# A change to a kernel

A Trainium2 kernel in Tile. Each change is traced through the code before it is run; then its result is given, and at the end why.

## The inputs

From the reference program:

~~~python
D_MODEL = 1024
BATCH = 1
SEQ = 1024
DEPTH = 1
HEAD_DIM = 64
ATTN_HEADS = 8
RWKV_HEADS = 8
ATTN_WIDTH = ATTN_HEADS * HEAD_DIM
RWKV_WIDTH = RWKV_HEADS * HEAD_DIM
MIX_WIDTH = ATTN_WIDTH + RWKV_WIDTH
DECAY_LORA = 64
ICLR_LORA = 64
GATE_LORA = 128
RWKV_COLS = 3 * RWKV_WIDTH + DECAY_LORA + ICLR_LORA + GATE_LORA
IN_COLS = 3 * ATTN_WIDTH + RWKV_COLS
DILATED_PATTERNS = ((128, 1), (512, 4), (2048, 16))
ATTN_BLOCK = 128
D_FF = -(-8 * D_MODEL // (3 * 256)) * 256
NORM_EPS = 1e-6
LNX_EPS = 64e-5
kernel_name = 'hymba_dilated_attn_rwkv7_swiglu'
_first_inputs = setup_inputs
_narrow_inputs = setup_inputs
~~~

The reference program's inputs, by name, type and shape:

~~~text
x: float32 [1, 1024, 1024]
norm1_g: float32 [1, 1024]
w_in: float32 [1, 1024, 3328]
q_norm_g: float32 [1, 64]
k_norm_g: float32 [1, 64]
attn_out_g: float32 [1, 512]
rwkv_mu: float32 [1, 1792]
w0: float32 [1, 512]
w2: float32 [1, 64, 512]
a0: float32 [1, 512]
a2: float32 [1, 64, 512]
g2: float32 [1, 128, 512]
k_k: float32 [1, 512]
k_a: float32 [1, 512]
r_k: float32 [1, 8, 64]
lnx_g: float32 [1, 512]
lnx_b: float32 [1, 512]
w_out: float32 [1, 1024, 1024]
norm2_g: float32 [1, 1024]
w_gate: float32 [1, 1024, 2816]
w_up: float32 [1, 1024, 2816]
w_down: float32 [1, 2816, 1024]
~~~

## The kernel

This version passes the check below. Parts that the changes do not touch are left out, as marked.

~~~python
import math
from contextlib import ExitStack
import concourse.bass as bass
import concourse.tile as tile
from concourse import mybir
from concourse._compat import with_exitstack
F32 = mybir.dt.float32
F32R = mybir.dt.float32r
AF = mybir.ActivationFunctionType
ALU = mybir.AluOpType
AX = mybir.AxisListType
PSUM = bass.MemoryType.PSUM
DRAM = bass.MemoryType.DRAM
S = 1024
D = 1024
KT = 8
DFF = 2816
NFF = DFF // 128
# ... lines 19 to 25 stand in the diff
NVAL = 3
NPT = 4
GLAT = 5
HOLD = {"DVE": 200}
PASSES = 2
LATER = 1
GPOOL = 3
# ... lines 33 to 38 stand in the diff
NFIX = C_MASK
LAG = {"PE": 200, "ACT": 145, "DVE": 140, "POOL": 65, "SP": 900}
OWN = {"PE": 0, "ACT": 100, "DVE": 130, "POOL": 95, "SP": 900}
def bc(ap, shape):
    return ap.broadcast_to(shape)
class Op:
    def __init__(self, eng, name, fn, a, k):
        self.eng, self.name, self.fn, self.a, self.k = eng, name, fn, a, k
class Lane:
    def __init__(self, kind, eng):
        self.kind, self.eng = kind, eng
    def __getattr__(self, name):
        fn = getattr(self.eng, name)
        return lambda *a, **k: Op(self.kind, name, fn, a, k)
class Wait:
    def __init__(self, *marks):
        self.marks = marks
class Mark:
    def __init__(self, mark):
        self.mark = mark
class Get:
    def __init__(self, kind="bank", n=None):
        self.kind, self.n = kind, n
class Free:
    def __init__(self, tag, kind="bank"):
        self.tag, self.kind = tag, kind
# ... lines 65 to 67 left out
class Flow:
    def __init__(self):
        self.now, self.clk, self.marks, self.streams = 0.0, {}, {}, []
        self.slots, self.keys, self.count, self.shared = {}, {}, {}, set()
        self.free, self.weights = {}, 0.0
    def tile(self, pool, shape, dtype, name, tag=None, bufs=1):
        tag = tag or name
        t = pool.tile(shape, dtype, name=name, tag=tag, bufs=bufs)
        n = self.count.get((id(pool), tag), 0)
        self.count[id(pool), tag] = n + 1
        self.keys[t.tensor.name] = id(pool), tag, n % bufs
        return t
    def add(self, rank, gen):
        s = Stream(gen, rank)
        s.t = self.now
        self.streams.append(s)
        self.streams.sort(key=lambda s: s.rank)
        return s
    def scan(self, op):
# ... lines 87 to 91 left out
        args = [("out" if i == 0 else "in", v) for i, v in enumerate(op.a)] + list(op.k.items())
# ... lines 93 to 98 left out
        if op.eng == "PE":
            if op.name == "transpose":
                op.cost, op.m = 110, 128
            else:
                n, m, k = size(op.k["out"]), size(op.k["lhsT"]), op.k["lhsT"].shape[0]
                passes = 1 if op.k["lhsT"].dtype != F32 else PASSES if max(m, k) <= 64 else 4
                op.cost, op.m = 0.4167 * n * passes + 3, m
        elif op.eng == "SP":
            op.cost = 0
            op.bytes = 4 * max(size(v) * v.shape[0] for k, v in aps)
        elif op.eng == "POOL":
            op.cost = (280 if op.k.get("op") == ALU.pow else 100) + 93 * ptr + n * (168 if op.k.get("op") == ALU.pow else
                                            {"tensor_tensor": 2.15, "tensor_copy": 3.4}.get(op.name, 1.1))
        elif op.eng == "ACT":
# ... lines 113 to 115 left out
    def advance(self, s):
        while s.head is None and not s.done:
# ... lines 118 to 125 left out
            elif isinstance(s.head, Free):
# ... lines 127 to 130 left out
    def ready(self, s):
# ... lines 132 to 136 left out
        if isinstance(op, Get):
            t, n = sorted(self.free[op.kind].values()), op.n or 1
            return t[n - 1] if len(t) >= n else None
        r = self.clk.get(op.eng, 0.0)
        if op.eng == "SP":
            r = max(r, self.clk.get("queues", 0.0) - 3000)
        for keys, which in ((op.rd, 0), (op.wr, 0), (op.wr, 1)):
            for k in keys:
                if k in self.slots:
                    for e, t in self.slots[k][which].items():
                        if e != op.eng or (e == "SP" and (keys is op.rd or which)):
                            r = max(r, t + LAG[e] + (60 if op.eng == "PE" else 0))
# ... lines 149 to 151 left out
    def issue(self, s, r):
# ... lines 153 to 156 left out
        if isinstance(op, Get):
            free = self.free[op.kind]
            s.gift = sorted(free, key=free.get)[:op.n or 1]
# ... lines 160 to 165 left out
        if op.eng == "SP":
# ... lines 167 to 169 left out
        else:
            if op.eng == "PE":
                start = max(start, self.weights + 0.833 * op.m)
                self.weights = start
            self.clk[op.eng] = end = start + op.cost
        for keys, which in ((op.rd, 1), (op.wr, 0)):
            for k in keys:
                self.slots.setdefault(k, ({}, {}))[which][op.eng] = end
        s.t = end + (LAG["SP"] if op.eng == "SP" else 0)
# ... lines 179 to 181 left out
    def run(self, until):
        while True:
            best = None
            for s in self.streams:
                self.advance(s)
            held = {}
            for s in self.streams:
                if s.done:
                    continue
                r = self.ready(s)
                if r is None:
                    continue
                if isinstance(s.head, Op):
                    eng = s.head.eng
                    if eng in held and max(r, self.now) + s.head.cost > held[eng]:
                        continue
                    if eng in HOLD and s.rank == 3.1 and self.now < r <= self.now + HOLD[eng]:
                        held[eng] = min(r, held.get(eng, r))
                if best is None or r < best[0]:
                    best = r, s
                    if r <= self.now:
                        break
            self.streams = [s for s in self.streams if not s.done]
            if all(s.done for s in until):
                return
            assert best, [(s.gen.__name__, s.head.marks) for s in self.streams if isinstance(s.head, Wait)]
            self.now = max(self.now, best[0])
            self.issue(best[1], best[0])
@with_exitstack
def hymba_kernel(ctx: ExitStack, tc: tile.TileContext, x, w_in, w2a2, g2, w_out, w_gate, w_up,
                 w_down, vecs, norm1_g, norm2_g, attn_out_g, lnx_g, lnx_b, cst, tab, out):
    nc = tc.nc
    ctx.enter_context(tc.manual_schedule())
    flow = Flow()
    ACT, DVE, POOL = Lane("ACT", nc.scalar), Lane("DVE", nc.vector), Lane("POOL", nc.gpsimd)
    PE, SP = Lane("PE", nc.tensor), Lane("SP", nc.sync)
    T = flow.tile
    const = ctx.enter_context(tc.tile_pool(name="const", bufs=1))
    psum = ctx.enter_context(tc.tile_pool(name="psum", bufs=1, space=PSUM))
    dram = ctx.enter_context(tc.tile_pool(name="dram", bufs=1, space=DRAM))
    flow.shared.add(id(psum))
    flow.free["bank"] = {f"bank{i}": 0.0 for i in range(4)}
    def bank(tag):
        return T(psum, [128, 512], F32, tag)
    cs = const.tile([128, NFIX], F32, name="cs")
    vc = const.tile([128, NV], F32, name="vc")
    ident = cs[:, C_ID:C_ID + 128]
    nhalf = const.tile([128, 16], F32, name="nhalf")
    omm = const.tile([128, 14], F32, name="omm")
    w0h = const.tile([128, 8], F32, name="w0h")
    kah = const.tile([128, 8], F32, name="kah")
    def col(i):
        return vc[:, i:i + 1]
    q_d = [dram.tile([512, S], F32, name=f"q{p}_d") for p in "hl"]
    k_d = [dram.tile([512, S], F32, name=f"k{p}_d") for p in "hl"]
# ... lines 237 to 242 stand in the diff
        yield ACT.activation(hi, src, AF.Copy)
        yield eng.tensor_tensor(out=lo, in0=src, in1=hi.bitcast(F32), op=ALU.subtract)
    def passes(hi_a, lo_a, hi_b, lo_b):
        return ((hi_a, hi_b), (hi_a, lo_b), (lo_a, hi_b))
    def transposes(ps, src, n=4):
        for j in range(n):
            yield PE.transpose(out=ps[:, j * 128:(j + 1) * 128], in_=src[:, j * 128:(j + 1) * 128], identity=ident)
    def transpose_split(src, hi, lo, gain=None):
        for g in range(2):
            if gain:
                yield from gain(g)
            tag = yield Get()
            ps = bank(tag)
            yield from transposes(ps, src[:, 512 * g:512 * g + 512])
            n = 4 // len(hi[g])
            for j, (h, l) in enumerate(zip(hi[g], lo[g])):
                yield from split(ps[:, 128 * n * j:128 * n * j + 128 * n].rearrange("p (k t) -> p k t", k=n), h, l)
            yield Free(tag)
    def mm3(out, a, b, asl, bsl, ks=range(KT)):
        n, last = 0, 3 * len(ks) - 1
        for x_, y_ in passes(*a, *b):
            for k in ks:
                yield PE.matmul(out=out, lhsT=x_[:, k, asl], rhs=y_[:, k, bsl], start=(n == 0), stop=(n == last))
                n += 1
    def row_rsqrt(rs, ss, xt, sq):
        yield ACT.activation(sq, xt, AF.Square, accum_out=ss)
        yield POOL.tensor_scalar(out=ss, in0=ss, scalar1=1.0 / D, scalar2=1e-6, op0=ALU.mult, op1=ALU.add)
        yield pow_rsqrt(rs, ss)
    def norm_T(pool, xt, xn, gbc, hi, lo, e):
        rs = T(pool, [128, 1], F32, f"nrs{e}")
        yield from row_rsqrt(rs, T(pool, [128, 1], F32, f"nss{e}"), xt, xn)
        yield DVE.scalar_tensor_tensor(out=xn, in0=xt, scalar=rs[:, 0:1], in1=gbc, op0=ALU.mult, op1=ALU.mult)
        yield from transpose_split(xn, hi, lo)
    px = tc.tile_pool(name="px", bufs=1)
    PX = px.__enter__()
    p1 = tc.tile_pool(name="p1", bufs=1)
    P1 = p1.__enter__()
    def inputs(h, q, n):
        if h:
            return [T(P1, [128, 4, HB], F32R, f"xn1{q}{n}")]
# ... lines 283 to 285 left out
    xin = [[[inputs(h, q, n) for n in "hl"] for q in range(2)] for h in range(2)]
    tc.swap_default_side()
    pr = tc.tile_pool(name="pr", bufs=1)
    PR = pr.__enter__()
    tc.swap_default_side()
    pw = tc.tile_pool(name="pw", bufs=1)
    PW = pw.__enter__()
# ... lines 293 to 299 left out
    Ssets = [[T(PR, [128, 128], F32, f"S{i}{p}") for p in range(2)] for i in range(2)]
# ... lines 301 to 304 left out
    gains = [bank("chain0"), bank("chain1")]
    nrs = PR.tile([128, 8], F32, name="nrs")
    def intake():
        grow = T(PR, [1, D], F32, "grow", tag="kb")
        for i in range(8):
            tag, bufs = ([("M", 3)] * 3 + [("VS", 2)] * 2 + [("ra", 3)] * 3)[i]
            xts[i] = T(PR, [128, D], F32, "xt", tag=tag, bufs=bufs)
# ... lines 312 to 331 left out
    def warm():
        z = T(PR, [128, HB], mybir.dt.bfloat16, "z", tag="kbT", bufs=2)
        yield POOL.memset(z, 0.0)
        ps = bank("mm1")
        for i in range(NWARM):
            yield PE.matmul(out=ps, lhsT=z[:, 0:128], rhs=z, start=(i == 0), stop=(i == NWARM - 1))
    def spread():
        ones = T(PR, [1, 128], F32, "ones", tag="Sp", bufs=2)
        yield POOL.memset(ones, 1.0)
        yield Wait("grow")
        for g in range(2):
            yield PE.matmul(out=gains[g], lhsT=ones, rhs=xts["grow"][:, 512 * g:512 * g + 512], start=True, stop=True)
        yield Mark("gains")
    def prepare():
        yield POOL.memset(nhalf, -0.5)
        yield Wait("vecs")
        yield DVE.tensor_scalar(out=omm, in0=vc[:, V_MU:V_MU + 14], scalar1=-1.0, scalar2=1.0, op0=ALU.mult, op1=ALU.add)
        yield DVE.tensor_scalar(out=w0h, in0=vc[:, V_W0:V_W0 + 8], scalar1=0.5, scalar2=None, op0=ALU.mult)
        yield DVE.tensor_scalar(out=kah[:, 0:4], in0=vc[:, V_KA:V_KA + 4], scalar1=0.5, scalar2=None, op0=ALU.mult)
        yield DVE.tensor_scalar(out=kah[:, 4:8], in0=vc[:, V_KA:V_KA + 4], scalar1=-0.5, scalar2=1.0, op0=ALU.mult, op1=ALU.add)
        for p in Ssets:
            for s in p:
                yield POOL.memset(s, 0.0)
        for t in Rb + Ub:
            yield POOL.memset(t, 0.0)
        for t in Vb:
            yield POOL.memset(t.rearrange("p c t -> p (c t)"), 0.0)
        yield Wait("constants")
        yield Mark("prepared")
    def squares():
        sq = T(PR, [128, D], mybir.dt.bfloat16, "xsq", tag="rx")
        for i in range(8):
            yield Wait(("xin", i), *([("x", 3)] if i >= 4 else []))
            yield from row_rsqrt(nrs[:, i:i + 1], T(PR, [128, 1], F32, "nss", bufs=2), xts[i], sq)
            yield Mark(("rs", i))
    def norms(e):
        for i in range(e, 8, 4):
            h, o = i // 4, 128 * (i % 4)
            xn = xts[i]
            yield Wait(("rs", i), "gains")
            def gain(g):
                xg = xn[:, 512 * g:512 * g + 512]
                yield DVE.scalar_tensor_tensor(out=xg, in0=xg, scalar=nrs[:, i:i + 1], in1=gains[g], op0=ALU.mult, op1=ALU.mult)
            yield from transpose_split(xn, *[[[t[:, :, o:o + 128] for t in xin[h][q][n]] for q in range(2)] for n in range(2)], gain)
# ... lines 376 to 393 left out
    weights, products = {}, {}
# ... lines 395 to 407 left out
    def load_in():
        for n in range(len(turns)):
            for q in range(2):
                yield Wait(("inraw", n, q))
                raw = raws.pop((n, q))
                if 2 * n + q >= 3:
                    yield Wait(("inused", 2 * n + q - 3))
                hi = T(PW, [128, 4, 128], F32R, "inhi", bufs=3)
                lo = T(PW, [128, 4, 128], F32R, "inlo", bufs=3)
# ... lines 417 to 433 stand in the diff
            for a, b in passes(*weights["in", n, q], *xin[h][q]):
                for k in range(4):
                    yield PE.matmul(out=products[u, h][:, c0:c1], lhsT=a[:, k, :], rhs=b[k * len(b) // 4][:, k % (4 // len(b)), c0:c1],
                                    start=(q == 0 and i == 0), stop=(q == 1 and i == 11))
                    i += 1
        users, m = {0: (0, 0)}, 1
        products[0, 0] = bank("mm0")
        for part in range(2):
            yield Wait(*[("x", 2 * part + i) for i in range(2)])
# ... lines 443 to 448 left out
        for n, (u, hs) in enumerate(turns[1:], 1):
            for q in range(2):
                yield Wait(("inw", n, q))
                for h in hs:
                    if q == 0:
                        mm = m % 2
                        yield Wait(*([("taken",) + users[mm]] if mm in users else []), *([("x", i) for i in range(4, 8)] if h else []))
                        products[u, h] = bank(f"mm{mm}")
# ... lines 457 to 463 left out
    def feed(h):
        for u, blk in enumerate(blocks):
            yield Wait(("in", u, h))
            ps = products[u, h]
            yield Wait("prepared", "constants")
            if blk in ("wa", "gl") or blk[0] == "rkv":
                c = 12 if blk == "wa" else 13 if blk == "gl" else blk[1]
                t = {"wa": wa, "gl": gl}[blk][h] if blk in ("wa", "gl") else T(PW, [128, HB], F32, f"stage{h}", bufs=2)
                yield ACT.activation(t, ps, AF.Copy, scale=omm[:, c:c + 1])
# ... lines 473 to 478 left out
                yield Mark(("taken", u, h))
# ... lines 480 to 485 left out
                elif blk == "gl":
                    yield ACT.activation(t, t, AF.Tanh, scale=0.5)
                    yield POOL.tensor_scalar(out=t, in0=t, scalar1=0.5, scalar2=0.5, op0=ALU.mult, op1=ALU.add)
# ... lines 489 to 492 left out
            elif blk[0] == "qk":
                _, which, g = blk
                hs = slice(h * HB, (h + 1) * HB)
# ... lines 496 to 500 left out
                yield ACT.activation(order_(qs), psc, AF.Copy, scale=col((V_QG, V_KG)[which]))
                yield Mark(("taken", u, h))
# ... lines 503 to 505 left out
                rs = T(PW, [128, 8], F32, f"rsf{h}")
                yield pow_rsqrt(rs, sm)
                if which == 0:
                    yield POOL.tensor_scalar(out=rs, in0=rs, scalar1=0.125, scalar2=None, op0=ALU.mult)
                ex = T(PW, [128, 8, 64], F32, f"exf{h}", tag=f"tmpf{h}")
                yield from head_spread(rs, ex)
                tag = yield Get()
                rb = bank(tag)
                yield from transposes(rb, ex.rearrange("p a b -> p (a b)"))
                yield DVE.tensor_tensor(out=qs, in0=qs, in1=rb, op=ALU.mult)
                yield Free(tag)
                qh = T(PW, [128, HB], F32R, f"qh{h}", tag=f"tmpf{h}")
                yield ACT.activation(qh, qs, AF.Copy)
                yield POOL.tensor_tensor(out=qs.bitcast(F32R), in0=qs, in1=qh.bitcast(F32), op=ALU.subtract)
                for i, t in enumerate((qh.bitcast(F32), qs)):
                    yield SP.dma_start((q_d, k_d)[which][i][128 * g:128 * g + 128, hs], t)
                yield Mark(("qk", which, g, h))
            else:
                g = blk[1]
                vf = T(PW, [128, HB], F32, f"vf{h}", tag=f"stage{h}", bufs=2)
                yield ACT.activation(tokens(vf), ps.rearrange("f (j p r) -> f j p r", j=4, r=4), AF.Copy)
                yield Mark(("taken", u, h))
                tag = yield Get()
                pt = bank(tag)
                yield from transposes(pt, vf)
                if (u, h) == turns[-1][0:1] + turns[-1][1]:
                    vo = [T(PW, [128, 2, 2, 2, 64], F32R, f"v{i}{h}", tag=t, bufs=3) for i, t in enumerate(("inhi", "inlo"))]
                else:
                    vo = [T(PW, [128, 2, 2, 2, 64], F32R, f"v{i}{h}", tag=f"stage{h}", bufs=2) for i in range(2)]
                for i, t in enumerate(vo):
                    yield from split(pt[:, 256 * i:256 * i + 256].rearrange("p (j e d) -> p j e d", j=2, e=2), t[:, :, :, 0, :], t[:, :, :, 1, :])
                yield Free(tag)
                for i, t in enumerate(vo):
                    rows = slice(h * HB + 256 * i, h * HB + 256 * i + 256)
                    yield SP.dma_start(v_d[rows, 256 * g:256 * g + 256].rearrange("(j p) c -> p j c", p=128),
# ... lines 541 to 548 left out
    def feature_sums(sm, sq):
        tag = yield Get()
        ps = bank(tag)
        yield from transposes(ps, sq)
        yield DVE.tensor_reduce(out=sm, in_=ps.rearrange("p (a d) -> p a d", d=64), axis=AX.X, op=ALU.add)
        yield Free(tag)
    def head_spread(rs, ex):
        yield ACT.activation(ex, bc(rs.rearrange("p (a b) -> p a b", b=1), [128, 8, 64]), AF.Copy)
    units = {}
    ulist = [(b, h) for b in range(4) for h in range(2)]
    def rt(name, shape, bufs=1, tag=None):
        return T(PR, shape, F32, name, tag=tag, bufs=bufs)
# ... lines 561 to 590 left out
    def keys():
        for n in range(8):
# ... lines 593 to 606 left out
            rs = rt("rs", [128, 8])
# ... lines 608 to 857 left out
    def post():
        def b8(t):
            return bc(t.rearrange("p (a b) -> p a b", b=1), [128, t.shape[1], 64])
        for n in range(8):
# ... lines 862 to 883 left out
            eng = POOL if n < 7 else DVE
            for j0, j1 in [(0, 4)] if n < 7 else [(0, 2), (2, 4)]:
                yield Wait(("chain", n) if j1 == 4 else ("chain half", n))
                Y, s1 = u["Y"][:, j0:j1], u["s1"][:, 2 * j0:2 * j1]
# ... lines 888 to 890 left out
                s2 = rt(f"s2{j0}", [128, 8])[:, 0:ni]
# ... lines 892 to 912 left out
                rows = slice(hf * HB + 128 * j0, hf * HB + 128 * j1)
# ... lines 914 to 926 left out
        for n, (hf, h) in enumerate(visits):
# ... lines 928 to 935 left out
        for n, (hf, h) in enumerate(visits):
# ... lines 937 to 994 left out
    def near(w, h, i0, sb):
        hf, g, e = i0 // 4, h // 2, h % 2
# ... lines 997 to 999 left out
        first = [0 if hf == 0 else 3 if i == 4 else 4 for i in (i0, i0 + 1)]
# ... lines 1001 to 1034 left out
        po, tagO = None, None
# ... lines 1036 to 1038 left out
        for m in range(ng + 1):
# ... lines 1040 to 1048 left out
            if m:
# ... lines 1050 to 1053 left out
                if po is None:
                    tagO = yield Get()
                    po = bank(tagO)
# ... lines 1057 to 1077 left out
        yield DVE.tensor_reduce(out=O[:, i0:i0 + 2, e, :], in_=po[:, 256:512].rearrange("p (t s d) -> p t d s", t=2, s=2), axis=AX.X, op=ALU.add)
        yield Free(tagO)
        if hf:
# ... lines 1081 to 1086 left out
            eng = POOL if g < GPOOL else DVE
# ... lines 1088 to 1093 left out
    def far(w, h, sb):
# ... lines 1095 to 1098 left out
        ps = bank(tag)
# ... lines 1100 to 1110 left out
        yield DVE.tensor_scalar(out=st[:, 0, :], in0=st[:, 0, :], scalar1=-1.0, scalar2=None, op0=ALU.mult)
# ... lines 1112 to 1115 left out
        yield DVE.tensor_tensor(out=bl, in0=bc(st.rearrange("p s (a r) -> p s a r", a=1), [128, 2, 4, 4]),
                                in1=bc(perm[:, 128:132].rearrange("p (b i a) -> p b i a", b=1, a=1), [128, 2, 4, 4]), op=ALU.mult)
        tag = yield Get()
        ps = bank(tag)
# ... lines 1120 to 1122 left out
        yield PE.matmul(out=pq[:, 0:32], lhsT=perm[:, 0:128], rhs=bl.rearrange("p s i r -> p (s i r)"), start=True, stop=True)
# ... lines 1124 to 1130 left out
        slot = yield Get("pt")
        pt = T(PA, [128, 2, 512], F32R, f"pt{slot}")
        yield ACT.activation(pt[:, 0, :], ps, AF.Copy)
        yield DVE.tensor_tensor(out=pt[:, 1, :], in0=ps, in1=pt[:, 0, :].bitcast(F32), op=ALU.subtract)
# ... lines 1135 to 1137 left out
        po = bank(tag2)
# ... lines 1139 to 1144 left out
        po = bank(tag2)
        yield from transposes(po, OT)
        yield DVE.tensor_reduce(out=Of, in_=po.rearrange("p (i s d) -> p i d s", i=4, s=2), axis=AX.X, op=ALU.add)
        yield Free(tag2)
        yield Mark(("values", h, "far"))
    def finish():
        yield SP.dma_start(agb, bc(attn_out_g, [128, 512]))
        parts = []
        for hf in range(2):
            parts += [(g, 4 * hf, 4 * hf + 4) for g in range(3)] + [(3, i, i + 1) for i in range(4 * hf, 4 * hf + 4)]
        for g, i0, i1 in parts:
# ... lines 1156 to 1161 left out
            if g < 3:
                sq = T(PA, [128, 8, 64], F32, "osq")
                yield POOL.tensor_tensor(out=sq, in0=Of, in1=Of, op=ALU.mult)
                yield DVE.tensor_reduce(out=sf, in_=sq, axis=AX.X, op=ALU.add)
            yield POOL.tensor_scalar(out=sf, in0=sf, scalar1=1.0 / 64, scalar2=None, op0=ALU.mult)
# ... lines 1167 to 1171 left out
            eng = POOL if g < 3 else DVE
            yield eng.tensor_tensor(out=Of, in0=Of, in1=bc(ro.rearrange("p (a b) -> p a b", b=1), [128, 2 * ni, 64]), op=ALU.mult)
            yield eng.tensor_tensor(out=Oc, in0=Oc, in1=bc(agb[:, 128 * g:128 * g + 128].rearrange("p (a t) -> p a t", a=1), [128, ni, 128]), op=ALU.mult)
            for i in range(i0, i1):
                yield Mark(("finish", g, i))
    flow.run(rwkv)
    flow.free["bank"].update(chain0=flow.now, chain1=flow.now)
    tc.swap_default_side()
    pr.__exit__(None, None, None)
    pacc = ctx.enter_context(tc.tile_pool(name="pacc", bufs=1, reuse_waits="tile"))
    po_ = tc.tile_pool(name="po", bufs=1, reuse_waits="tile")
# ... lines 1183 to 1185 left out
    acc = [T(pacc, [128, D], F32, f"acc{i}") for i in range(8)]
# ... lines 1187 to 1191 left out
    def fetch_wo():
        for m in range(16):
# ... lines 1194 to 1198 left out
            woraw[n, h] = raw = T(PO, [128, HB], F32, "woraw", bufs=NRAW)
            k = worder[n]
            yield SP.dma_start(raw, w_out[k * 128:(k + 1) * 128, h * HB:(h + 1) * HB])
            yield Mark(("woraw", n, h))
    def load_wo():
        for n, k in enumerate(worder):
            if n == 4:
                yield Wait(("outp", 0, 7))
            wo[k] = [T(PO, [128, D], F32R, f"wo{l}{k % 4}") for l in "hl"]
            for h in range(2):
                hs = slice(h * HB, (h + 1) * HB)
                yield Wait(("woraw", n, h))
                yield from split(woraw[n, h], wo[k][0][:, hs], wo[k][1][:, hs], POOL if n > 3 or h else DVE)
                yield Mark(("wosplit", n, h))
            yield Mark(("wo", k))
    def residual():
        for i in range(8):
            yield Wait(("mixed", 0, i), ("wo", 7))
            yield SP.dma_start(acc[i], x[i * 128:(i + 1) * 128, :])
# ... lines 1218 to 1224 left out
    def mix_T():
        for n, (r, i) in enumerate(steps):
# ... lines 1227 to 1232 left out
            tag = yield Get()
            ps = bank(tag)
            if r == 0:
                yield from transposes(ps, mixes[i], nk)
            else:
                for g in range(nk):
                    yield PE.transpose(out=ps[:, 128 * g:128 * g + 128], in_=outs[g][:, i].rearrange("p e d -> p (e d)"), identity=ident)
            if r == 0:
                yield from split(ps.rearrange("p (k t) -> p k t", k=4), mh, ml)
            else:
                yield from split(ps.rearrange("p (k r t) -> p k r t", k=4, r=4), *[t.rearrange("p k (t r) -> p k r t", r=4) for t in (mh, ml)])
            yield Free(tag)
            mixT[r, i] = mh, ml
            yield Mark(("mixed", r, i))
    def outproj():
        for n, (r, i) in enumerate(steps):
# ... lines 1249 to 1251 left out
            for hf in range(2):
                hs = slice(hf * HB, (hf + 1) * HB)
                if n:
                    yield Wait(("added",) + steps[n - 1] + (hf,))
                tag = yield Get()
                ps = bank(tag)
                sums[r, i, hf] = ps, tag
                m = 0
                for j, k in enumerate(ks):
                    yield Wait(("wo", k))
                    for a, w in ((mh, 0), (mh, 1), (ml, 0)):
                        yield PE.matmul(out=ps, lhsT=a[:, j, :], rhs=wo[k][w][:, hs], start=(m == 0), stop=(m == 3 * len(ks) - 1))
                        m += 1
                yield Mark(("osum", r, i, hf))
            yield Mark(("outp", r, i))
    def add_up():
        for r, i in steps:
            yield Wait(("residual", i))
            for hf in range(2):
                hs = slice(hf * HB, (hf + 1) * HB)
                yield Wait(("osum", r, i, hf))
                ps, tag = sums[r, i, hf]
# ... lines 1274 to 1285 stand in the diff
    flow.run(dense)
    pw.__exit__(None, None, None)
    p1.__exit__(None, None, None)
    flow.free["bank"].update(mm0=flow.now, mm1=flow.now)
    pa = tc.tile_pool(name="pa", bufs=1, reuse_waits="tile")
    PA = pa.__enter__()
    agb = T(PA, [128, 512], F32, "agb")
    perm = PA.tile([128, 132], F32, name="perm")
    stats = [[T(PA, [128, 8, 2], F32, f"{n}{g}") for n in ("den", "so")] for g in range(4)]
    flow.free["pt"] = {n: flow.now for n in range(NPT)}
    flow.free["sb"] = {n: flow.now for n in range(NSB)}
    attn = [flow.add(7.9, finish()), flow.add(7.6, value_load()), flow.add(7.6, tables())]
    attn += [flow.add(8.2 + 0.01 * w, attend(w)) for w in range(NW)]
    def first_round():
        yield Wait(("outp", 0, 7))
    attn.append(flow.add(30, first_round()))
    flow.run(attn)
# ... lines 1303 to 1406 stand in the diff
    import numpy as np
    p = np.arange(128)
    cst = np.zeros((128, NCST), np.float32)
    cst[:, C_ID:C_ID + 128] = np.eye(128)
    s, t = p[:, None] % 64, p[None, :] % 64
    cst[:, C_MASK:C_MASK + 128] = np.where(p[None, :] < 64, s <= t, s < t)
    cst[:, C_SCAN:C_SCAN + HB] = np.arange(HB)[None, :] % LC > 0
    cst[:, C_MERGE:C_MERGE + 32] = (p[:, None] % 32 >= 16) & (np.arange(32)[None, :] < 16)
    i, tt = np.arange(8)[None, :, None], np.arange(16)[None, None, :]
    cst[:, C_UINIT:C_UINIT + 128] = (8 * (p[:, None, None] // 64) + i == tt).reshape(128, 128)
# ... lines 1417 to 1423 left out
    mult = ((d >= 0) & (d <= 128)).astype(np.int64) + ((d >= 0) & (d <= 512) & (d % 4 == 0)) + ((d >= 0) & (d % 16 == 0))
# ... lines 1425 to 1427 left out
def _layout(inputs):
    import numpy as np
    a = {n: np.asarray(v) for n, v in inputs.items()}
    w = {n: a[n][0] for n in ("w_in", "g2", "w_out", "w_gate", "w_up", "w_down")}
# ... lines 1432 to 1440 left out
def kernel(**inputs):
# ... lines 1442 to 1447 left out
    args.append(nc.dram_tensor("out_0_dram", (S, D), F32, kind="ExternalOutput").ap())
# ... lines 1449 to 1451 left out
    return r.results[0]["out_0_dram"].reshape(1, S, D)
~~~

## The check

Each version is built for the chip and then run in the instruction-level simulator with its race detector on. The run must end, and the outputs must be finite and agree with the reference within bounds. A version can fail by a data race, a semaphore race, a deadlock, NaN or inf, wrong values, a read of memory that it has not written, or a refusal by the build. The simulator fills memory that was never written with NaN and refuses most reads of bytes that still belong to an earlier tile. Tile gives a tile its slot at its first write; tiles of one tag take their slots in the order in which the code first writes them, while other ready work may be reordered; a deadlock over slots is found when the kernel is built.

## Change 1, to the kernel above

~~~diff
--- before.py
+++ after.py
@@ -19,7 +19,6 @@
 HB = 512
 LC = 64
 NC8 = HB // LC
-GS = 2
 NW = 7
 NSB = 8
 NRAW = 5
@@ -33,6 +32,9 @@
 NFIRST = 3
 NWARM = 18
 NLAST = 2
+NA = 2
+NOPS = 5
+NFRAW = 6
 KAPPA = -0.5 * math.exp(-0.5)
 V_MU, V_W0, V_A0, V_KK, V_KA, V_RK, V_QG, V_KG, NV = 0, 14, 18, 22, 26, 30, 34, 35, 36
 C_ID, C_MASK, C_SCAN, C_MERGE, C_UINIT, C_PERM, NCST = 0, 128, 256, 768, 800, 928, 1060
@@ -237,6 +239,7 @@
     rkv_d = dram.tile([1536, S], F32, name="rkv_d")
     v_d = dram.tile([S, 1024], F32, name="v_d")
     mix_d = dram.tile([S, 512], F32, name="mix_d")
+    h_d = dram.tile([DFF, S], F32, name="h_d")
     def pow_rsqrt(o, i):
         return POOL.tensor_tensor(out=o, in0=i, in1=nhalf[:, 0:o.shape[1]], op=ALU.pow)
     def split(src, hi, lo, eng=DVE):
@@ -417,17 +420,6 @@
                 yield from split(raw, hi, lo, POOL)
                 weights["in", n, q] = hi, lo
                 yield Mark(("inw", n, q))
-    def load_weights(pool, srcs, name, rbufs=1, sbufs=2, eng=DVE):
-        for u, src in enumerate(srcs):
-            raw = T(pool, [128, KT, 128], F32, name + "raw", bufs=rbufs)
-            yield SP.dma_start(raw, src)
-            if u >= sbufs:
-                yield Wait((name, u - sbufs, 1))
-            hi = T(pool, [128, KT, 128], F32R, name + "hi", bufs=sbufs)
-            lo = T(pool, [128, KT, 128], F32R, name + "lo", bufs=sbufs)
-            yield from split(raw, hi, lo, eng)
-            weights[name, u] = hi, lo
-            yield Mark((name + "w", u))
     def inproj():
         def product(u, h, n, q, c0=0, c1=HB):
             i = 0
@@ -1274,12 +1266,52 @@
                 yield DVE.tensor_tensor(out=acc[i][:, hs], in0=ps, in1=acc[i][:, hs], op=ALU.add)
                 yield Free(tag)
                 yield Mark(("added", r, i, hf))
-    def norms2(e, ne, half, pool):
-        for i in range(4 * half + e, 4 * half + 4, ne):
-            o = 128 * (i % 4)
+    def norms2(e):
+        for i in range(e, 4, 2):
+            o = slice(128 * i, 128 * i + 128)
             yield Wait("g2", ("added", 1, i, 0), ("added", 1, i, 1))
-            xn = T(pool, [128, D], F32, f"nxn{e}")
-            yield from norm_T(pool, acc[i], xn, g2bc, *[[[t[half][:, 4 * q:4 * q + 4, o:o + 128]] for q in range(2)] for t in (xnh, xnl)], e)
+            xn = T(pf, [128, D], F32, f"nxn{e}")
+            yield from norm_T(pf, acc[i], xn, g2bc, *[[[ff[x][n][:, :, o]] for x in ("B11", "B21")] for n in range(2)], e)
+            yield Mark(("x2", i))
+    def combine(e):
+        for i in range(4 + e, 8, 2):
+            o = slice(128 * (i - 4), 128 * (i - 4) + 128)
+            yield Wait(("added", 1, i, 0), ("added", 1, i, 1), ("x2", 2 + e))
+            xn = T(pf, [128, D], F32, f"nxn{e}")
+            rs = T(pf, [128, 1], F32, f"nrs{e}")
+            yield from row_rsqrt(rs, T(pf, [128, 1], F32, f"nss{e}"), acc[i], xn)
+            yield DVE.scalar_tensor_tensor(out=xn, in0=acc[i], scalar=rs[:, 0:1], in1=g2bc, op0=ALU.mult, op1=ALU.mult)
+            tags = yield Get(n=2)
+            ps = [bank(t) for t in tags]
+            for q in range(2):
+                yield from transposes(ps[q], xn[:, 512 * q:512 * q + 512])
+            p12, p22 = [p.rearrange("p (k t) -> p k t", k=4) for p in ps]
+            (h11, l11), (h21, l21), (h22, l22) = [[t[:, :, o] for t in ff[x]] for x in ("B11", "B21", "B22")]
+            (h1, l1), (h2, l2), (h3, l3), (h4, l4) = [[t[:, :, o] for t in ff[x]] for x in ("T1", "T2", "T3", "T4")]
+            tt = T(pf, [128, 2, 4, 128], F32, f"tt{e}", tag=f"nxn{e}")
+            t1, t2 = tt[:, 0], tt[:, 1]
+            t3, t4 = [T(pf, [128, 4, 128], F32, f"t{j}") for j in (3, 4)]
+            def less(o_, a_, b_, eng=DVE):
+                return eng.tensor_tensor(out=o_, in0=a_, in1=b_, op=ALU.subtract)
+            yield less(t1, p12, h11.bitcast(F32))
+            yield POOL.tensor_tensor(out=t1, in0=t1, in1=l11.bitcast(F32), op=ALU.subtract)
+            yield ACT.activation(h22, p22, AF.Copy)
+            yield ACT.activation(t3, p22, AF.Copy)
+            yield DVE.tensor_tensor(out=t3, in0=t3, in1=p12, op=ALU.subtract)
+            yield less(t2, p22, t1)
+            yield less(l22, p22, h22.bitcast(F32))
+            for t in tags:
+                yield Free(t)
+            yield ACT.activation(h1, t1, AF.Copy)
+            yield ACT.activation(h3, t3, AF.Copy)
+            yield POOL.tensor_tensor(out=t4, in0=h21.bitcast(F32), in1=t2, op=ALU.subtract)
+            yield less(l1, t1, h1.bitcast(F32))
+            yield ACT.activation(h2, t2, AF.Copy)
+            yield DVE.tensor_tensor(out=t4, in0=t4, in1=l21.bitcast(F32), op=ALU.add)
+            yield less(l3, t3, h3.bitcast(F32), POOL)
+            yield less(l2, t2, h2.bitcast(F32))
+            yield ACT.activation(h4, t4, AF.Copy)
+            yield less(l4, t4, h4.bitcast(F32))
             yield Mark(("x2", i))
     ph3 = [flow.add(3.8, fetch_wo()), flow.add(7.4, load_wo()), flow.add(7.5, mix_load()), flow.add(7.7, residual()), flow.add(7.7, mix_T()),
            flow.add(7.8, add_up()), flow.add(9.5, outproj())]
@@ -1303,104 +1335,206 @@
     pa.__exit__(None, None, None)
     px.__exit__(None, None, None)
     pf = ctx.enter_context(tc.tile_pool(name="pf", bufs=1, reuse_waits="tile"))
-    wgv = w_gate.rearrange("(k p) c -> p k c", p=128)
-    wuv = w_up.rearrange("(k p) c -> p k c", p=128)
-    ffsrc = [w[:, :, f * 128:(f + 1) * 128] for f in range(NFF) for w in (wgv, wuv)]
-    xnh, xnl = [T(pf, [128, KT, HB], F32R, f"x2h{h}") for h in range(2)], [T(pf, [128, KT, HB], F32R, f"x2l{h}") for h in range(2)]
+    wv = [w.rearrange("(q k p) c -> q p k c", q=2, p=128) for w in (w_gate, w_up)]
+    ff = {x: [T(pf, [128, 4, HB], F32R, f"{x}{n}") for n in "hl"] for x in ("B11", "B21")}
     g2bc = T(pf, [128, D], F32, "g2bc")
     def load_g2():
         yield SP.dma_start(g2bc, bc(norm2_g, [128, D]))
         yield Mark("g2")
+    def fresh(name, tag=None):
+        return T(pf, [128, 4, 128], F32, name, tag=tag)
+    fraws, nop, fops = {}, [0], {}
+    pieces = [(p, 0, q) for p in range(NA) for q in range(2)] + [(p, 1, q) for p in range(NA) for q in range(2)]
+    pieces += [(p, r, q) for p in range(NA, NFF) for r in range(2) for q in range(2)]
+    blocks2 = [(th, f, j, "down") for th in range(2) for f in range(NFF) for j in range(3)]
+    rawlist = pieces + blocks2
+    def fetch_ff():
+        for n, key in enumerate(rawlist):
+            if n >= NFRAW:
+                yield Wait(("rawfree", rawlist[n - NFRAW]))
+            raw = T(pf, [128, 4, 128], F32, "fraw", bufs=NFRAW)
+            if n < len(pieces):
+                p, r, q = key
+                yield SP.dma_start(raw, wv[r][q][:, :, p * 128:(p + 1) * 128])
+            else:
+                th, f, j = key[0:3]
+                flat = raw.rearrange("p k t -> p (k t)")
+                if j == 0:
+                    yield Wait(("h", f, th))
+                    yield SP.dma_start(flat, h_d[f * 128:(f + 1) * 128, th * HB:(th + 1) * HB])
+                else:
+                    yield SP.dma_start(flat, w_down[f * 128:(f + 1) * 128, (j - 1) * HB:j * HB])
+            fraws[key] = raw
+            yield Mark(("raw", key))
+    def operand(key, src, eng):
+        n = nop[0]
+        nop[0] += 1
+        if n >= NOPS:
+            yield Wait(("opused", n - NOPS))
+        hi = T(pf, [128, 4, 128], F32R, "oph", bufs=NOPS)
+        lo = T(pf, [128, 4, 128], F32R, "opl", bufs=NOPS)
+        yield from split(src, hi, lo, eng)
+        fops[key] = hi, lo, n
+        yield Mark(("op", key))
+    def prepare_ff():
+        def first(p):
+            for q in range(2):
+                yield Wait(("raw", (p, 0, q)))
+                yield from operand((p, ("A11", "A12")[q]), fraws[p, 0, q], POOL)
+        for p in range(NA):
+            yield from first(p)
+        for p in range(NFF):
+            yield Wait(*[("raw", (p, r, q)) for r in range(2) for q in range(2)])
+            a11, a12, a21, a22 = [fraws[p, r, q] for r in range(2) for q in range(2)]
+            if p >= NA:
+                yield from operand((p, "A11"), a11, POOL)
+            s1 = fresh("sw1")
+            yield POOL.tensor_tensor(out=s1, in0=a21, in1=a22, op=ALU.add)
+            s2 = fresh("sw2")
+            yield DVE.tensor_tensor(out=s2, in0=s1, in1=a11, op=ALU.subtract)
+            yield from operand((p, "S2"), s2, DVE)
+            if p >= NA:
+                yield from operand((p, "A12"), a12, POOL)
+            s3 = fresh("sw3")
+            yield POOL.tensor_tensor(out=s3, in0=a11, in1=a21, op=ALU.subtract)
+            yield Mark(("rawfree", (p, 0, 0)))
+            yield Mark(("rawfree", (p, 1, 0)))
+            yield from operand((p, "S3"), s3, DVE)
+            yield from operand((p, "S1"), s1, DVE)
+            yield from operand((p, "A22"), a22, POOL)
+            yield Mark(("rawfree", (p, 1, 1)))
+            s4 = fresh("sw4", "sw3")
+            yield DVE.tensor_tensor(out=s4, in0=a12, in1=s2, op=ALU.subtract)
+            yield Mark(("rawfree", (p, 0, 1)))
+            yield from operand((p, "S4"), s4, DVE)
+        for key in blocks2:
+            yield Wait(("raw", key))
+            yield from operand(key, fraws[key], DVE)
+            yield Mark(("rawfree", key))
     flow.add(7, load_g2())
-    first = [flow.add(8.05, norms2(e, 2, 0, pf)) for e in range(2)]
-    flow.add(20, load_weights(pf, ffsrc, "ff", rbufs=2))
+    first = [flow.add(8.05, norms2(e)) for e in range(2)]
+    flow.add(20, fetch_ff())
+    flow.add(20.5, prepare_ff())
     flow.run(ph3 + first)
     tc.swap_default_side()
     po_.__exit__(None, None, None)
     tc.swap_default_side()
     PG = ctx.enter_context(tc.tile_pool(name="pg", bufs=1, reuse_waits="tile"))
-    flow.add(8.05, norms2(0, 2, 1, pf))
-    flow.add(8.05, norms2(1, 2, 1, PG))
-    hsplit, downs = {}, {}
+    ff.update({x: [T(PG, [128, 4, HB], F32R, f"{x}{n}") for n in "hl"] for x in ("B22", "T1", "T2", "T3", "T4")})
+    for e in range(2):
+        flow.add(8.05, combine(e))
+    banks2 = {}
+    plan = [(p, x) for x in ("P1", "P2") for p in range(NA)]
+    for p in range(NFF):
+        plan += [(p, x) for x in ("P1", "P6", "P2", "P7", "P5", "P4", "P3") if p >= NA or x not in ("P1", "P2")]
+    terms = {"P1": ("A11", "B11", "a", None), "P2": ("A12", "B21", "a", "s1"), "P3": ("S4", "B22", "d", "C22"),
+             "P4": ("A22", "T4", "c", "u3"), "P5": ("S1", "T1", "d", None), "P6": ("S2", "T2", "b", None), "P7": ("S3", "T3", "c", None)}
     def ffproj():
-        for u, h in [(u, h) for h in range(2) for u in range(2)] + [(u, h) for u in range(2, 2 * NFF) for h in range(2)]:
-            yield Wait(("ffw", u), *([("fftaken", u - 1, h)] if u else [("x2", i) for i in range(4 * h, 4 * h + 4)]))
-            tag = yield Get()
-            ps = bank(tag)
-            yield from mm3(ps, weights["ff", u], (xnh[h], xnl[h]), slice(0, 128), slice(0, HB))
-            products["ff", u, h] = ps, tag
-            yield Mark(("ff", u, h))
+        for p, x in plan:
+            w, b, acc_, taken = terms[x]
+            yield Wait(("op", (p, w)), *[("x2", i) for i in (range(4) if b in ("B11", "B21") else range(4, 8))])
+            if taken:
+                yield Wait((taken, p))
+                ps = banks2[p, acc_][0]
+            else:
+                tag = yield Get()
+                ps = bank(tag)
+                banks2[p, acc_] = ps, tag
+            wh, wl, n = fops[p, w]
+            i = 0
+            for a_, b_ in passes(wh, wl, *ff[b]):
+                for k in range(4):
+                    yield PE.matmul(out=ps, lhsT=a_[:, k, :], rhs=b_[:, k, :], start=(i == 0 and not taken), stop=(i == 11), skip_group_check=True)
+                    i += 1
+            yield Mark(("opused", n))
+            yield Mark((x, p))
+    sg0, s1s = {}, {}
+    def gates():
+        for x, p in [(x, p) for x in range(2) for p in range(NA)] + [(x, p) for p in range(NA, NFF) for x in range(2)]:
+            yield Wait((("P1", "P2")[x], p))
+            ps, tag = banks2[p, "a"]
+            if x == 0:
+                if p >= NA:
+                    yield Wait(("u2", p - NA))
+                s1s[p] = T(PG, [128, HB], F32, "first", bufs=NA)
+                yield ACT.activation(s1s[p], ps, AF.Copy)
+                yield Mark(("s1", p))
+            else:
+                if p >= NA:
+                    yield Wait(("h", p - NA, 0))
+                sg0[p] = T(PG, [128, HB], F32, "sg0", bufs=NA)
+                yield ACT.activation(sg0[p], ps, AF.Silu)
+                yield Free(tag)
+                yield Mark(("sg0", p))
     def hidden():
-        for f in range(NFF):
-            sg = T(PG, [128, S], F32, "sg")
-            for h in range(2):
-                yield Wait(("ff", 2 * f, h))
-                yield ACT.activation(sg[:, h * HB:(h + 1) * HB], products["ff", 2 * f, h][0], AF.Silu)
-                yield Free(products["ff", 2 * f, h][1])
-                yield Mark(("fftaken", 2 * f, h))
-            if f >= 2 * GS:
-                yield Wait(("down", f // GS - 2))
-            hh = T(PG, [128, S], F32R, "hh", bufs=2 * GS)
-            hl = T(PG, [128, S], F32R, "hl", bufs=2 * GS)
-            for h in range(2):
-                hs = slice(h * HB, (h + 1) * HB)
-                yield Wait(("ff", 2 * f + 1, h))
-                yield DVE.tensor_tensor(out=sg[:, hs], in0=products["ff", 2 * f + 1, h][0], in1=sg[:, hs], op=ALU.mult)
-                yield Free(products["ff", 2 * f + 1, h][1])
-                yield Mark(("fftaken", 2 * f + 1, h))
-                yield from split(sg[:, hs], hh[:, hs], hl[:, hs])
-            hsplit[f] = hh, hl
-            yield Mark(("h", f))
-    def load_down():
-        for f in range(NFF):
-            raw = T(PG, [128, D], F32, "wdraw")
-            yield SP.dma_start(raw, w_down[f * 128:(f + 1) * 128, :])
-            if f >= 2 * GS - 1:
-                yield Wait(("down", (f - 2 * GS + 1) // GS))
-            dh = T(PG, [128, D], F32R, "dh", bufs=2 * GS - 1)
-            dl = T(PG, [128, D], F32R, "dl", bufs=2 * GS - 1)
-            yield from split(raw, dh, dl)
-            downs[f] = dh, dl
-            yield Mark(("d", f))
+        def plus(o, p, name, other):
+            return DVE.tensor_tensor(out=o, in0=banks2[p, name][0], in1=other, op=ALU.add)
+        for p in range(NFF):
+            rows = slice(p * 128, (p + 1) * 128)
+            yield Wait(("P6", p), ("s1", p), *[("x2", i) for i in range(4, 8)])
+            uu = T(pf, [128, 2, HB], F32, "uu", tag="nxn0")
+            u2, u3 = uu[:, 0, :], uu[:, 1, :]
+            yield plus(u2, p, "b", s1s[p])
+            yield Free(banks2[p, "b"][1])
+            yield Mark(("u2", p))
+            yield Wait(("P7", p))
+            yield plus(u3, p, "c", u2)
+            yield Mark(("u3", p))
+            yield Wait(("P5", p))
+            up1 = T(pf, [128, 2, HB], F32, "up1", tag="nxn1")
+            c22, c12 = up1[:, 0, :], up1[:, 1, :]
+            yield plus(c22, p, "d", u3)
+            yield Mark(("C22", p))
+            yield Wait(("P4", p), ("sg0", p))
+            c21 = T(pf, [128, HB], F32, "up0", tag="g2bc")
+            yield plus(c21, p, "c", u2)
+            yield Free(banks2[p, "c"][1])
+            yield POOL.tensor_tensor(out=c21, in0=c21, in1=sg0[p], op=ALU.mult)
+            yield SP.dma_start(h_d[rows, 0:HB], c21)
+            yield Mark(("h", p, 0))
+            yield Wait(("P3", p))
+            yield plus(c12, p, "d", u2)
+            yield Free(banks2[p, "d"][1])
+            yield ACT.activation(c12, c12, AF.Silu)
+            yield DVE.tensor_tensor(out=c22, in0=c22, in1=c12, op=ALU.mult)
+            yield SP.dma_start(h_d[rows, HB:S], c22)
+            yield Mark(("h", p, 1))
+    downs = {}
     def down():
-        m, tags = 0, None
-        for g in range(NFF // GS):
-            fs = range(g * GS, (g + 1) * GS)
-            for f in fs:
-                yield Wait(("h", f), ("d", f))
-            if not tags:
-                tags = yield Get(n=2)
-            for i in range(8):
-                ts = slice(i * 128, (i + 1) * 128)
+        yield Wait(("P3", NFF - 1))
+        for th in range(2):
+            for f in range(NFF):
+                h, d0, d1 = [(th, f, j, "down") for j in range(3)]
+                for i in range(4):
+                    for hf, d in enumerate((d0, d1)):
+                        if i == 0:
+                            yield Wait(("op", h), ("op", d))
+                        if f == 0:
+                            tag = yield Get()
+                            downs[th, i, hf] = bank(tag), tag
+                        m = 0
+                        for a_, b_ in passes(*fops[h][0:2], *fops[d][0:2]):
+                            yield PE.matmul(out=downs[th, i, hf][0], lhsT=a_[:, i, :], rhs=b_.rearrange("p k t -> p (k t)"),
+                                            start=(f == 0 and m == 0), stop=(f == NFF - 1 and m == 2), skip_group_check=True)
+                            m += 1
+                        if f == NFF - 1:
+                            yield Mark(("dsum", th, i, hf))
+                for key in (h, d0, d1):
+                    yield Mark(("opused", fops[key][2]))
+    def finals():
+        for th in range(2):
+            for i in range(4):
+                j = 4 * th + i
                 for hf in range(2):
                     cs_ = slice(hf * HB, (hf + 1) * HB)
-                    if m >= 2:
-                        yield Wait(("added", m - 2))
-                    po = bank(tags[m % 2])
-                    n = 0
-                    for f in fs:
-                        for a, b in passes(*hsplit[f], *downs[f]):
-                            yield PE.matmul(out=po, lhsT=a[:, ts], rhs=b[:, cs_], start=(n == 0), stop=(n == 3 * GS - 1))
-                            n += 1
-                    products["down", m] = po
-                    yield Mark(("dsum", m))
-                    m += 1
-            yield Mark(("down", g))
-    def accumulate():
-        m = 0
-        for g in range(NFF // GS):
-            for i in range(8):
-                for hf in range(2):
-                    cs_ = slice(hf * HB, (hf + 1) * HB)
-                    yield Wait(("dsum", m))
-                    yield DVE.tensor_tensor(out=acc[i][:, cs_], in0=products["down", m], in1=acc[i][:, cs_], op=ALU.add)
-                    yield Mark(("added", m))
-                    m += 1
-                    if g == NFF // GS - 1 and (hf or i == 7):
-                        cs_ = cs_ if i == 7 else slice(0, D)
-                        yield SP.dma_start(out[i * 128:(i + 1) * 128, cs_], acc[i][:, cs_])
-    flow.run([flow.add(21, load_down()), flow.add(22, hidden()),
-              flow.add(23, accumulate()), flow.add(24, down()), flow.add(25, ffproj())])
+                    yield Wait(("dsum", th, i, hf))
+                    ps, tag = downs[th, i, hf]
+                    yield DVE.tensor_tensor(out=acc[j][:, cs_], in0=ps, in1=acc[j][:, cs_], op=ALU.add)
+                    yield Free(tag)
+                    if hf or j == 7:
+                        cs_ = cs_ if j == 7 else slice(0, D)
+                        yield SP.dma_start(out[j * 128:(j + 1) * 128, cs_], acc[j][:, cs_])
+    flow.run([flow.add(21, gates()), flow.add(22, hidden()), flow.add(22.5, finals()), flow.add(24, down()), flow.add(25, ffproj())])
 _INS = ["x", "w_in", "w2a2", "g2", "w_out", "w_gate", "w_up", "w_down", "vecs", "norm1_g", "norm2_g",
         "attn_out_g", "lnx_g", "lnx_b", "cst", "tab"]
 def _constants():
~~~

### Trace

1. Diff, in order.
- Constants: `GS` goes; `NA = 2`, `NOPS = 5`, `NFRAW = 6` come.
- `h_d` is a new DRAM tile [2816,1024]. `load_weights` goes, with its `(name, u - sbufs, 1)` wait.
- `norms2(e)` covers tokens 0-511 and writes `ff["B11"]` and `ff["B21"]`.
- `combine(e)` covers i=4..7. It writes B22 and T1..T4, with tags `nxn{e}`, `t3`, `t4` and two banks.
- `fetch_ff`, `operand` and `prepare_ff` use tags `fraw` (6), `oph`/`opl` (5), `sw1`, `sw2`, `sw3`.
- `ffproj` makes seven products in banks a, b, c, d. `gates` and `hidden` use `first`, `sg0`, `nxn0`, `nxn1`, `g2bc`, and store to `h_d`.
- `down` and `finals` accumulate 22 blocks in eight banks, then add and store.

2. Algebra. S1=A21+A22, S2=S1-A11, S3=A11-A21, S4=A12-S2. T1=B12-B11, T2=B22-T1, T3=B22-B12, and T4=B21-T2, which is negated. Bank c holds P7, then P7+P4, so c21=U2+P7+P4 is correct with the negated T4. Bank d holds P5, giving c22=U3+P5. With P3 added, c12=U2+P5+P3. Bank a gives P1+P2. Gate is paired with up for each token half. All four results are right.

3. PSUM accumulation. P2, P3 and P4 use `start=False` on a bank opened by P1, P5 and P7. They wait on `s1`, `C22` and `u3`, which are marked after the reads. The Trainium skill's PSUM page says a matmul without the first flag adds where the bit is set, that other engines' accesses do not change the bits, and that a synchronised read inside a group is allowed. Each output is 512 fp32, one whole bank, so no second group clears its bits.

4. Legality. `less(t1, p12, h11)` has one PSUM input. T3 goes through `ACT.activation(t3, p22)` and then subtracts p12, so no DVE operation takes two PSUM tensors. The POOL operations in `combine` touch t1, t4, l3 and SBUF operands only.

5. Space, per partition.
- pf: B11/B21 32768, g2bc 4096, fraw 12288, oph/opl 20480, sw 6144, nxn 8192, t3/t4 4096, small about 128. Sum 88192.
- acc 32768. PG: five pairs 81920, first 4096, sg0 4096. Sum 90112.
- const: 512+144+64+56+32+32 = 840.
- Total about 211912 against about 208 KiB. It fits by about 1 KiB. Separate t3/t4 per stream would need 4096 more, so they are shared.

6. Operand ring of five. The order is A11(0), A12(0), A11(1), A12(1), S2(0), S3(0), with n=0..5. n=5 waits `("opused", 0)`, marked by P1(0), which needs only n=0. At p=2 the order is A11, S2, A12, S3, S1, A22, S4, and the plan uses P1, P6, P2, P7, P5, P4, P3, the same order. No cycle arises. In the last phase each trip uses three operands from five slots, and each is marked used after its block.

7. Raw ring of six. The first six are (0,0,0), (0,0,1), (1,0,0), (1,0,1), (0,1,0), (0,1,1). Those are enough for p=0. The seventh waits `rawfree (0,0,0)`, marked after `s3`. S4's last read of a12 comes before its mark. This ring advances.

8. Reused tags in `hidden`: `uu` takes `nxn0`, `up1` takes `nxn1`, `up0` takes `g2bc`. The first trip waits for x2 of 4..7, so `combine` has finished with all three. Later trips stay within one stream, where emission order keeps each tile's accesses before the next tile's first write.

9. `h_d`: `fetch_ff` waits `("h", f, th)`, emitted after the store, and the tile's own tracking supplies the DRAM wait. Banks: p=0 and p=1 hold two a banks while the combines take four, out of eight. `down` starts after `P3` of the last p, and banks a to d are freed by `gates` and `hidden`.

10. Tags in `combine`. `nxn{e}` and `nrs{e}` carry e, but `t3, t4 = [T(pf, [128, 4, 128], F32, f"t{j}") ...]` does not, and bufs is 1. Can both streams have a t3 open at once? Both are added by `flow.add(8.05, combine(e))`, after `flow.run(ph3 + first)` has completed every `added` and every `x2` 0..3. Their waits are therefore already met, and i=4 and i=5 start together. No mark joins the two streams.

11. Does `Get(n=2)` serialise them? The eight banks are bank0-3, chain0-1 and mm0-1. The a banks take two, so both pairs are granted. It does not.

12. Times by the Flow's costs. Stream 1 trails stream 0 by roughly one 1024-wide ACT or DVE pass, about 1.1-1.3 us. Taking the end of stream 0's transposes as 0: ACT h22 runs to about 0.8 and t3 is written by about 1.4. DVE subtracts p12 near 1.6-2.3, t2 waits for the POOL pass of t1 and runs to about 3.0, and l22 follows. Only then are `activation(h3, t3)` and the POOL `less(l3, t3, ...)` emitted, from about 3 us to beyond 4. Stream 1's `activation(t3, p22)` becomes ready near 2-3 us, inside that window.

13. Does the Flow hold it back? `ready` adds times only for accesses already issued on slot `(pool, tag, n % bufs)`. Stream 0's unissued reads of t3 are not among them. Elsewhere in the change, a ring that one stream fills and another reads is guarded by explicit waits, such as `Wait(("u2", p - NA))` before `first`. Parts of `advance` and `ready` are left out; the printed part shows no tile ownership.

14. Consequence. The ACT queue receives stream 1's first write of t3 before stream 0's h3 read of the old t3. The new tile needs the slot, which is released only after h3 and l3. h3 stands behind that write on the same queue, and `tc.manual_schedule()` keeps ACT's instructions in the order written. That is a slot cycle. t4 has the same form between POOL's first write and the later `h4`/`l4` reads.

15. Weighing. The algebra, PSUM groups, rings and space close. The shared single-slot t3/t4 between two concurrent streams is the one unclosed place, and it is met at build time. The forecast is a deadlock over slots, with doubt left by the unseen scheduler lines and by approximate timings.

Verdict before the run: it deadlocks (chance of passing: 36 in 100).

### Result

The version deadlocked.

~~~text
DeadlockException: Deadlock detected!
Tile fraw_9797 (needed by I-9798, InstDMACopy from kernel.py::183) is waiting for a slot of tag 'fraw' (without tag= or offset=, a tile's tag is its name) of pool 'pf' (bufs=6); all of that tag's slots are held by fraw_9292, fraw_9296, fraw_9301, fraw_9317, fraw_9505, fraw_9681.
Tile t3_9599 (needed by I-9623, InstActivation from kernel.py::183) is waiting for a slot of tag 't3' (without tag= or offset=, a tile's tag is its name) of pool 'pf' (bufs=1); all of that tag's slots are held by t3_9585.
If the tiles on a line above must be live at the same time, raise bufs= for their tag or give some of them another tag.
  line 1583, in kernel: with tile.TileContext(nc) as tc:
~~~

## Trying a fix

Step 14 found it: t3_9599's first write, I-9623, an ACT activation, waits for t3_9585 (bufs=1), whose later reads queue behind it. The fraw_9797 line likely follows from the blocked queues. Waiting for the previous index's x2 mark orders t3 and t4 within step 5's space.

~~~diff
--- before.py
+++ after.py
@@ -1291,4 +1291,5 @@
             tt = T(pf, [128, 2, 4, 128], F32, f"tt{e}", tag=f"nxn{e}")
             t1, t2 = tt[:, 0], tt[:, 1]
+            yield Wait(("x2", i - 1))
             t3, t4 = [T(pf, [128, 4, 128], F32, f"t{j}") for j in (3, 4)]
             def less(o_, a_, b_, eng=DVE):
~~~

Mark x2 of i-1 follows every t3 and t4 read, so each new first write is emitted after the old tile's last use. Waits only point to smaller i, and i=4 waits for x2 3, already marked. Two waiting pairs and two a banks take six of eight banks. No bytes are added. The remaining risk is a fault hidden later, in numbers or races; the fraw, operand and hidden rings recount cleanly. Chance of passing: 86 in 100.

The patched version passed the check.

The run confirms that the added wait removes the stall; it does not show which `fraw` reader was blocked, and the patched version was not run on a chip. It cures the fault, giving up some overlap: `less(t1, ...)` and h22 now wait too, so the wait could stand just before `ACT.activation(t3, p22, AF.Copy)`. "Two waiting pairs" is false: one pair waits while the other stream works. The bound of six banks still holds, since each stream holds at most one pair.

## Why change 1 failed

The message gives the deciding rule: a tile whose tag has no free slot waits for one. The code gives the order of emission, and under a manual schedule a read emitted later on one engine's queue cannot release a slot for a write emitted earlier. Before the change `norms2` took its SBUF tiles under `nxn{e}`, `nrs{e}` and `nss{e}`, one set per stream, so no single-slot SBUF tag joined the two streams.

On a chip. The build stops while the instructions are being ordered, so no program exists and nothing reaches a chip.

The trace in hindsight. The forecast was right, by the right cause. Step 10 decided it, and step 14 gave the cycle on the ACT queue. One claim is too strong: step 14 says t4 "has the same form", but t4's first write is on POOL while its reads by h4 and l4 are on ACT and DVE, so writer and readers share no queue as they do for t3, and a cycle there would need a further link that the trace does not show. Step 5's sum adds up to 88192 + 32768 + 90112 + 840 = 211912 bytes, but its constants are not padded to 32 bytes as its small tiles are: `vc` takes 160 bytes and not 144, `omm` takes 64 and not 56, so the constants take 864 and the total is 211936. That is still below about 208 KiB, and the patched version, which adds no tile, bears out that space sufficed. Step 12's times are guesses, because the ACT cost lines are left out; step 13 also rested partly on left-out lines. Step 7's "This ring advances" holds for the waits it checked; the message shows `fraw` stalled as well, likely behind t3. The message does not name t4, and the wait of the patched version also keeps its uses apart.

To carry over. When a change runs two streams of one generator under a manual schedule, check every tag that both streams use. It is safe if it has a slot for each tile that can be live at once, or if each new tile's first write is emitted after the last use of the tile whose slot it needs, for instance behind a wait for a mark that follows that use. A first write emitted earlier deadlocks when a use of the old tile must wait behind it, on the same queue or through other instructions.
